# A change to a kernel

A Trainium2 kernel in raw Bass for eight cores. Each change is traced through the code before it is run; then its result is given, and at the end why.

## The inputs

From the reference program:

~~~python
D_MODEL = 1024
BATCH = 16
SEQ = 2048
DEPTH = 2
CHUNK = 64
D_PLE = 256
EPS = 1e-6
A_HEADS = 8
A_HEAD_DIM = 64
A_WIDTH = A_HEADS * A_HEAD_DIM
A_LEFT_CHUNKS = 8
A_BAND = (A_LEFT_CHUNKS + 1) * CHUNK
REL_MAX = 128
B_HEADS = 4
B_NOPE = 128
B_ROPE = 64
B_VDIM = 128
B_WIDTH = B_HEADS * B_VDIM
Q_LORA = 256
KV_LORA = 128
ROPE_THETA = 10000.0
Q_BLOCK = 128
MAX_POS_OFFSET = 4096
D_MIX = A_WIDTH + B_WIDTH
IN_SIZES = (A_WIDTH, A_WIDTH, A_WIDTH, A_WIDTH, Q_LORA, KV_LORA, B_ROPE, B_WIDTH)
D_IN = 4 * A_WIDTH + Q_LORA + KV_LORA + B_ROPE + B_WIDTH
kernel_name = "hybrid_chunked_relpos_mla_trunk"
def setup_inputs(seed: int = 0) -> dict:
    key = jax.random.key(seed)
    ks = jax.random.split(key, 20)
    f32 = jnp.float32
    nrm = lambda k, shape, fan_in: jax.random.normal(k, shape, f32) * (fan_in ** -0.5)
    gain = lambda k, shape: 1.0 + 0.05 * jax.random.normal(k, shape, f32)
    x = jax.random.normal(ks[0], (BATCH, SEQ, D_MODEL), f32)
    p = jax.random.normal(ks[1], (DEPTH, BATCH, SEQ, D_PLE), f32)
    offs = jax.random.randint(ks[2], (BATCH, 1), 0, MAX_POS_OFFSET, dtype=jnp.int32)
    positions = (jnp.arange(SEQ, dtype=jnp.int32)[None, :] + offs).astype(jnp.int32)
    return {
        "x": x,
        "p": p,
        "positions": positions,
        "norm_mix": gain(ks[3], (DEPTH, D_MODEL)),
        "w_in": nrm(ks[4], (DEPTH, D_MODEL, D_IN), D_MODEL),
        "rel_bias": 0.5 * jax.random.normal(ks[5], (DEPTH, A_HEADS, 2 * REL_MAX + 1), f32),
        "g_q": gain(ks[6], (DEPTH, Q_LORA)),
        "w_uq": nrm(ks[7], (DEPTH, Q_LORA, B_HEADS * (B_NOPE + B_ROPE)), Q_LORA),
        "g_kv": gain(ks[8], (DEPTH, KV_LORA)),
        "w_ukv": nrm(ks[9], (DEPTH, KV_LORA, B_HEADS * (B_NOPE + B_VDIM)), KV_LORA),
        "w_out": nrm(ks[10], (DEPTH, D_MIX, D_MODEL), D_MIX),
        "norm_ple": gain(ks[11], (DEPTH, D_MODEL)),
        "w_pe": nrm(ks[12], (DEPTH, D_PLE, D_MODEL), D_PLE),
        "w_pg": nrm(ks[13], (DEPTH, D_MODEL, D_MODEL), D_MODEL),
        "b_pg": 0.02 * jax.random.normal(ks[14], (DEPTH, D_MODEL), f32),
        "norm_final": gain(ks[15], (D_MODEL,)),
    }
~~~

## The kernel

This version passes the check below. Parts that the changes do not touch are left out, as marked.

~~~python
import contextlib
import numpy as np
import concourse.bass as bass
import concourse.mybir as mybir
from concourse.bass_utils import run_bass_kernel_spmd
F32 = mybir.dt.float32
BF16 = mybir.dt.bfloat16
I32 = mybir.dt.int32
AF = mybir.ActivationFunctionType
ALU = mybir.AluOpType
NCORES = 8
SEQ = 2048
# ... lines 13 to 22 left out
T_QA, T_KA, T_VA, T_GA, T_CQ, T_CKV, T_KR, T_GB = 0, 4, 8, 12, 16, 18, 19, 20
NTILE = 24
W1_ORDER = (16, 18, 20, 22, 8, 10, 4, 6, 0, 2, 12, 14)
SCORE_BANKS = (2, 3, 7)
# ... lines 27 to 31 left out
class Counts:
# ... lines 33 to 36 left out
    def up(self, name, *key):
        self.value[name] = self.value.get(name, 0) + 1
        self.when[(name,) + key] = self.value[name]
        return self.handles.get(name), 1
    def landed(self, name, *key):
        self.value[name] = self.value.get(name, 0) + 16
        self.when[(name,) + key] = self.value[name]
        return self.handles.get(name), 16
    def same(self, name, key, other):
        self.when[(name,) + key] = self.when[(name,) + other]
    def at(self, name, *key):
        return name, self.when[(name,) + key] if self.handles else 1
class NoInstruction:
    def then_inc(self, sem, n):
        return self
class Stream:
# ... lines 53 to 57 left out
    def wait_ge(self, name, value):
        if self.h is None or self.passed.get(name, 0) >= value:
            return
        self.passed[name] = value
        if self.next_wait is not None and self.next_wait[0] != name:
            self.h.wait_ge(self.counts.handles[self.next_wait[0]], self.next_wait[1])
        self.next_wait = (name, value)
# ... lines 65 to 76 left out
    def matmul(self, out, lhsT, rhs, start, stop, skip=False):
        return self.place(lambda h: h.matmul(out, lhsT=lhsT, rhs=rhs, start=start, stop=stop, skip_group_check=skip))
    def transpose(self, out, in_, ident):
        return self.place(lambda h: h.transpose(out, in_, ident))
    def act(self, out, in_, func, scale=1.0, bias=None):
        if bias is None:
            return self.place(lambda h: h.activation(out=out, in_=in_, func=func, scale=scale))
        return self.place(lambda h: h.activation(out=out, in_=in_, func=func, scale=scale, bias=bias))
    def tt(self, out, in0, in1, op):
        return self.place(lambda h: h.tensor_tensor(out=out, in0=in0, in1=in1, op=op))
# ... lines 87 to 101 left out
    def dma(self, out, in_):
        return self.place(lambda h: h.dma_start(out=out, in_=in_))
# ... lines 104 to 130 left out
class Pace:
# ... lines 132 to 137 left out
        self.ring = [0.0] * len(SCORE_BANKS)
        self.turn = 0
# ... lines 140 to 146 left out
    def on_act(self, after, us):
        self.act = max(self.act, after + self.LAG) + us
        return self.act + 0.1
    def on_dve(self, after, us):
        self.dve = max(self.dve, after + self.LAG) + us
        return self.dve + 0.1
# ... lines 153 to 157 left out
    def take_ring(self, free):
        self.ring[self.turn % len(self.ring)] = free
        self.turn += 1
# ... lines 161 to 167 left out
    def spend(self, pe, act, steps):
        for s in steps:
            kind = s[0]
            if kind == "z":
                _, l, _, tile, part = s
# ... lines 173 to 177 left out
                elif part == 1:
# ... lines 179 to 189 left out
                    elif T_KA <= tile < T_VA:
                        self.take_round(self.on_dve(self.pe, 0.7))
                    elif tile < T_KA:
                        self.take_round(max(self.on_act(self.pe, 0.6), self.on_dve(self.pe, 0.7)))
                    else:
                        self.take_round(self.on_dve(self.on_act(self.pe, 0.6), 0.7))
            elif kind in ("lsum", "xrow", "lrow", "absorb", "out"):
                self.pe = max(self.pe, self.next_round()) + {"lsum": 0.35, "absorb": 0.25, "out": 1.73}.get(kind, 0.15)
                us = {"lsum": 0.3, "absorb": 0.7, "out": 0.7}.get(kind)
                self.take_round(self.on_dve(self.pe, us) if us else self.on_act(self.pe, 0.3))
            elif kind in ("lq", "ltr", "xsum"):
                self.pe = max(self.pe, self.ring[self.turn % len(self.ring)]) + {"lq": 0.43, "ltr": 0.3, "xsum": 0.4}[kind]
                if kind == "ltr" or (kind == "lq" and s[3] % 2 == 0):
                    self.take_ring(self.on_act(self.pe, 0.6))
# ... lines 204 to 213 stand in the diff
                self.on_dve(0.0, 2.0)
            elif kind in ("xsq", "hcast"):
                self.on_act(0.0, 0.55)
            elif kind == "gsq":
                self.on_act(0.0, 0.55)
# ... lines 219 to 221 left out
    def when(self, s):
# ... lines 223 to 225 left out
        bank = self.ring[self.turn % len(self.ring)]
        return bank if s[0] == "scores" else max(bank, self.done[s])
# ... lines 228 to 299 left out
    after = [[] for _ in range(nu + 8)]
    last_a = max(k for k in range(nu) if units[k][0] == "a")
    for k, (kind, hh, j, last) in enumerate(units):
# ... lines 303 to 317 left out
def project_steps(l, n):
    def z(tile):
        act = 0.0 if tile == T_KR or T_KA <= tile < T_VA else 1.0 if l == 0 and T_CQ <= tile < T_CKV else 0.5
        return [(0.86, 0.0, [("z", l, n, tile, 0)]), (0.86, act, [("z", l, n, tile, 1)])]
    absorb = [(0.25, 0.0, [("absorb", l, kc)]) for kc in range(2)]
    one = absorb + [(0.0, 0.0, [("tables", l, 0)])] if l > 0 and n == 0 else []
    one += z(T_CQ) + z(T_CQ + 1) + z(T_CKV) + z(T_GB)
    one += [(0.3, 0.0, [("lsum", l, n)])] + z(T_GB + 1) + [(0.15, 0.2, [("lrow", l, n)] + ([("fills",)] if l == 0 and n == 0 else []))]
    one += z(T_GB + 2) + z(T_GB + 3)
# ... lines 327 to 351 stand in the diff
        if l == 0:
            more = {sums[0]: ("xsum", n + 1, 1), sums[1]: ("xsum", n + 1, 0), sums[1] + 1: ("xpow", l, n + 1), row: ("xrow", l, n + 1)}
            for c in range(4):
                more[squares[0] + c] = ("xsq", n + 1, 4 + c)
                more[squares[1] + c] = ("xsq", n + 1, c)
        else:
            more = {end - 46: ("xpow", l, n + 1), end - 43: ("xrow", l, n + 1)}
        for i, s in more.items():
            put[i] = (0.4 if s[0] == "xsum" else 0.1, 0.5 if s[0] == "xsq" else 0.2, s)
        if start:
            for k in range(12):
                steps[k + 1][2].append(("rope", 0, k) if k < 11 else ("sin", 0))
                steps[end - 32 + k][2].append(("rope", 1, k) if k < 11 else ("sin", 1))
            steps[end - 19][2].append(("bload", 0, 0))
# ... lines 366 to 436 left out
def plan():
    steps = [("begin",)] + [("xsq", 0, c) for c in range(4)] + [("xsum", 0, 0)] + [("xsq", 0, c) for c in range(4, 8)]
    steps += [("xsum", 0, 1), ("xpow", 0, 0), ("xrow", 0, 0)] + [("xout", 0, 0, c) for c in range(8)] + [("w0",)]
    for l in range(2):
        one, two = project_steps(l, 0)
        for _, _, s in one + two:
            steps += s
        for n in range(1, NG):
            ta, tb = attention_steps(l, n - 1)
            one, two = project_steps(l, n)
# ... lines 447 to 469 left out
def banks(steps):
    table = {}
    turn = [0, 0, 0, 0]
    wide = False
    def take(key, which, ring):
        table[key] = ring[turn[which] % len(ring)]
        turn[which] += 1
    for s in steps:
        kind = s[0]
        if kind == "z" and s[4] in (0, 2):
            wide = False
# ... lines 481 to 491 stand in the diff
                take(s + (1,), 0, ROUND_BANKS)
        elif kind in ("out", "gate", "grow", "frow"):
            if kind == "gate":
                wide = True
            if wide:
                take(s, 1, WIDE_BANKS)
            else:
                take(s, 0, ROUND_BANKS)
        elif kind == "emit":
            take(s, 2, EMB_BANKS)
    return table
def build_program():
    nc = bass.Bass("TRN2", target_bir_lowering=False)
    def din(name, shape, dt):
        return nc.dram_tensor(name, shape, dt, kind="ExternalInput").ap()
    def dscr(name, shape, dt):
        return nc.dram_tensor(name, shape, dt, kind="Internal").ap()
# ... lines 509 to 515 left out
    w_qr_d = din("w_qr", [2, 128, 2, 512], F32)
# ... lines 517 to 527 left out
    BANK = banks(PLAN)
    EMUL = {0: (0, 256, 128), 1: (0, 384, 0), 2: (128, 512, 0), 3: (256, 512, 0), 4: (0, 128, 256)}
    EMUL0 = {0: (0, 256, 128), 1: (128, 384, 128), 2: (256, 512, 128), 3: (384, 512, 128)}
    top = contextlib.ExitStack()
    def SB(name, shape, dt):
        return top.enter_context(nc.sbuf_tensor("sb_" + name, shape, dt))
    with top:
        PSA = top.enter_context(nc.psum_tensor("psa", [128, 8 * 512], F32))
        PS = [PSA[:, i * 512:(i + 1) * 512] for i in range(8)]
# ... lines 537 to 543 stand in the diff
        SG = SB("sg", [128, 3 * 2048], BF16)
        KA = SB("ka", [128, 4096], BF16)
        QA = SB("qa", [128, 4096], BF16)
        VA = SB("va", [128, 2, 4, 520], BF16)
        CKT = SB("ckt", [128, 5, 1024], BF16)
        CKV = SB("ckvt", [128, 20, 130], BF16)
        ONA = SB("ona", [128, 2048], BF16)
        ONB = SB("onb", [128, 2048], BF16)
        MX = SB("mx", [128, 8, 512], BF16)
        PTB = SB("pt", [128, 4096], BF16)
        SC = SB("sc", [128, 8192], BF16)
        CS = SB("cs", [128, 2, 512], F32)
        XS = SB("xs", [128, 4096], BF16)
        RB = SB("rb", [128, 2, 512], F32)
# ... lines 558 to 575 left out
        def scf(i):
            return SC[:, i * 1024:(i + 1) * 1024].bitcast(F32)
# ... lines 578 to 590 left out
        CQN = [ptv(6), ptv(7)]
# ... lines 592 to 651 left out
        STAT = {}
        turn = 0
# ... lines 654 to 660 left out
        def slab_before(l, n):
            return (l, n - 1) if n > 0 else (l - 1, NG - 1)
        C = Counts()
        def tensor_program(h):
            pe = Stream(h, C)
            free = {}
            def open_bank(bank):
                for ev in free.pop(bank, ()):
                    pe.wait_ge(*C.at(*ev))
# ... lines 670 to 689 left out
            def banded_scores(l, n, k, hh, ti, bank):
                c, half = hh // 2, hh % 2
                if k < 2:
                    if (l, n) == (0, 0):
                        pe.wait_ge(*C.at("gmem", "ckv"))
                    pe.wait_ge(*C.at("aproj", l, n, "qa", T_QA + 3))
                    pe.wait_ge(*C.at("dproj", l, n, T_QA + 3))
                tl = TILES[n][ti]
                for i, (j, q0, q1) in enumerate(tl):
                    ring = n % 2 if j >= 0 else (n + 1) % 2
                    a = ring * 2048 + c * 512 + j % 4 * 128
                    m = pe.matmul(PS[bank][:, q0 * 128:q1 * 128], KA[:, a:a + 128], qav[:, c, half, q0 * 128:q1 * 128], True, True)
                    if i == len(tl) - 1:
# ... lines 703 to 708 stand in the diff
                          True, False)
                pe.matmul(PS[bank][:, c0:SL], CKT[:, slot, 512 + jj * 128:512 + (jj + 1) * 128],
                          QB[:, q + 2048 + hh * 512 + c0:q + 2048 + (hh + 1) * 512], False, True).then_inc(*C.up("psc", l, n, k))
            def banded_values(l, n, k, hh, ti, state):
                if ti == 0:
                    state["left"] = [5 if n % NSL else q + 1 for q in range(4)]
                    open_bank(ACC_A)
                pe.wait_ge(*C.at("dmul", l, n, k))
                tl = TILES[n][ti]
                for j, q0, q1 in tl:
                    ring = n % 2 if j >= 0 else (n + 1) % 2
# ... lines 720 to 736 left out
            for s in PLAN:
                kind = s[0]
                if kind == "z":
                    _, l, n, tile, part = s
# ... lines 741 to 745 left out
                        free[bank] = [("aproj", l, n, "va", tile - T_VA)]
                    else:
                        zgroup(l, n, tile, range(part * 4, part * 4 + 4), bank)
                        free[bank] = [("dproj", l, n, tile)]
                        if T_CQ <= tile < T_CKV:
                            free[bank] = [("aproj", l, n, "cq", tile - T_CQ)]
                        elif T_QA <= tile < T_KA:
                            free[bank] = [("aproj", l, n, "qa", tile), ("dproj", l, n, tile)]
# ... lines 754 to 776 left out
                elif kind == "lsum":
# ... lines 778 to 780 left out
                    for j in range(4):
                        for i in range(2):
                            pe.wait_ge(*(C.at("dproj", l, n, "sq", i) if l > 0 else C.at("aproj", l, n, "sq", i)))
                            sq = SQ[:, i, :] if l > 0 else CQN[i]
                            pe.matmul(PS[bank][:, j:j + 1], sq[:, j * 128:(j + 1) * 128], ones_b[:, 0:1], i == 0, i == 1)
                    for j in range(4):
                        pe.wait_ge(*C.at("aproj", l, n, "sq", 2))
# ... lines 788 to 807 left out
                elif kind == "absorb":
                    _, l, kc = s
# ... lines 810 to 817 left out
                    m.then_inc(*C.up("plat", *s))
                    free[bank] = [("dproj",) + s]
                elif kind == "ltr":
# ... lines 821 to 823 left out
                    pe.wait_ge(*C.at("dproj", l, n, "ckt"))
                    for j in range(4):
                        m = pe.transpose(PSB[bank][:, j * 128:(j + 1) * 128], CKT[:, n % 5, j * 128:(j + 1) * 128], ident_b[:])
                    m.then_inc(*C.up("plat", *s))
                    free[bank] = [("aproj", l, n, "ckv")]
                elif kind == "lq":
                    _, l, n, hh = s
                    bank = BANK[s]
                    open_bank(bank)
                    pe.wait_ge(*C.at("dproj", "absorb", l, 1))
                    for kc in range(2):
                        pe.wait_ge(*C.at("dproj", l, n, "cqn", kc))
                        m = pe.matmul(PS[bank], wabs[:, kc, hh * 128:(hh + 1) * 128], CQN[kc], kc == 0, kc == 1)
                    m.then_inc(*C.up("plat", *s))
# ... lines 838 to 852 stand in the diff
                    bank = BANK[s]
                    open_bank(bank)
                    if u == "a":
                        banded_scores(l, n, k, hh, j, bank)
                    else:
                        latent_scores(l, n, k, hh, j, bank)
# ... lines 859 to 889 left out
                elif kind == "bmix":
# ... lines 891 to 894 left out
                    pe.wait_ge(*C.at("aproj", "btail", l, n, hh))
# ... lines 896 to 898 left out
                elif kind == "out":
# ... lines 900 to 903 left out
                    for kc in range(8):
                        pe.wait_ge(*C.at(f"wo{kc // 2}", l))
# ... lines 906 to 965 left out
        def scalar_program(h):
# ... lines 967 to 970 left out
            turn = 0
            def gate(l, n, tile, bank, f):
# ... lines 973 to 975 left out
                ac.act(scf(f), PS[bank], AF.Tanh, 0.5).then_inc(*C.up("aproj", l, n, "tanh", tile))
                tanh_read[f] = ("dproj", l, n, tile)
            def row_copy(s, m, bank):
# ... lines 979 to 982 left out
                ac.act(RWO[0:m, w, :], PS[bank][0:m, 0:128], AF.Copy).then_inc(*C.up("arow", *s))
                rows_sent[w] = (f"row{w}",) + s
            for s in PLAN:
# ... lines 986 to 1008 left out
                elif kind == "xrow":
                    if s == ("xrow", 0, 0):
                        ac.wait_ge(*C.at("prow", *s))
                        ac.act(RB[:, 0, :], PS[BANK[s + (0,)]], AF.Copy).then_inc(*C.up("arow", *s))
                    else:
                        row_copy(s, 4, BANK[s + (0,)])
                elif kind == "z":
                    _, l, n, tile, part = s
                    bank = BANK["z", l, n, tile]
                    if part == 0:
                        continue
                    if part == 2:
                        j = tile - T_VA
                        if n == 0:
                            ac.wait_ge(*C.at("gmem", "va", l))
                        ac.wait_ge(*C.at("pz", l, n, tile))
                        ac.act(VA[:, n % 2, j, :].rearrange("p (h d) -> p h d", d=65)[:, :, 0:64],
                               PS[bank].rearrange("p (h d) -> p h d", d=64), AF.Copy).then_inc(*C.up("aproj", l, n, "va", j))
                    elif T_QA <= tile < T_KA:
                        ac.wait_ge(*C.at("pz", l, n, tile))
                        ac.act(qav[0:64, tile - T_QA, 0, :], PS[bank][0:64, :], AF.Copy).then_inc(
# ... lines 1030 to 1035 stand in the diff
                            ac.wait_ge(*C.at("aproj", l, n, "cq", i))
                            ac.act(CQN[i], scf(2 + i), AF.Square).then_inc(*C.up("aproj", l, n, "sq", i))
                    elif tile == T_CKV:
                        ac.wait_ge(*C.at("dproj", l, n, tile))
                        ac.act(ptv(5), scf(4), AF.Square).then_inc(*C.up("aproj", l, n, "sq", 2))
                    elif tile >= T_GB or T_GA <= tile < T_CQ:
                        gate(l, n, tile, bank, turn % 2)
                        turn += 1
                elif kind == "lrow":
                    if s == ("lrow", 0, 0):
                        for g in range(2):
                            ac.wait_ge(*C.at("prow", *s, g))
                            ac.act(scf(7) if g == 0 else RB[:, 1, :], PS[BANK[s + (g,)]], AF.Copy).then_inc(*C.up("arow", *s, g))
                    else:
                        row_copy(s, 8, BANK[s + (0,)])
                elif kind == "ltr":
                    _, l, n = s
# ... lines 1053 to 1058 stand in the diff
                        for k in range(4):
                            ac.wait_ge(*C.at(f"rope1_{k}", 2))
                    ac.wait_ge(*C.at("plat", *s))
                    a = n % 2 * 4096 + hh * 512
                    ac.act(QB[:, a:a + 512], PS[BANK[s]], AF.Copy).then_inc(*C.up("aproj", l, n, "qb", hh))
                elif kind == "scores":
# ... lines 1065 to 1073 left out
                elif kind == "btail":
                    o = s[3] % 2
                    ac.wait_ge(*C.at("ptail", *s))
                    ac.act(ONB[:, 1024 + o * 512:1024 + (o + 1) * 512], PSB[BANK[s]][:, 0:512], AF.Copy).then_inc(*C.up("aproj", *s))
                elif kind == "hcast":
                    _, l, n, c = s
                    ac.wait_ge(*C.at("dwide", "out", l, n, c))
                    ac.act(hb2(n % 2, c), hch(HBUF[l][n], c), AF.Copy, gple[:, l, c:c + 1]).then_inc(*C.up("awide", *s))
# ... lines 1082 to 1100 left out
                elif kind == "frow":
# ... lines 1102 to 1104 left out
                    ac.act(RB[:, 1, :], PS[BANK[s]], AF.Copy).then_inc(*C.up("arow", *s))
        def vector_program(h):
            dv = Stream(h, C)
            rows_landed = {}
            def rope_angle(i, k):
# ... lines 1110 to 1115 left out
                if k == 0:
                    dv.wait_ge(*(C.at("dpar") if i == 0 else C.at("arope", 0)))
                    dv.wait_ge(*C.at(f"pos{i}", i))
                    dv.ts(a0, pos, invf[:, 0:1], ALU.mult).then_inc(*C.up("drope", i, k))
                elif k == 1:
                    dv.ts(ki, a0, float(1 / (2 * np.pi)), ALU.mult).then_inc(*C.up("drope", i, k))
                elif k == 2:
                    dv.stt(a0, ki, -TWO_PI_HI, a0, ALU.mult, ALU.add).then_inc(*C.up("drope", i, k))
                elif k == 3:
                    dv.stt(a0, ki, -TWO_PI_LO, a0, ALU.mult, ALU.add).then_inc(*C.up("drope", i, k))
                elif k == 4:
                    dv.ts(kf, a0, PI, ALU.is_gt, -2 * PI, ALU.mult).then_inc(*C.up("drope", i, k))
                elif k == 6:
                    dv.ts(kf, a0, -PI, ALU.is_lt, 2 * PI, ALU.mult).then_inc(*C.up("drope", i, k))
                elif k == 8:
                    dv.ts(a1, a0, PI / 2, ALU.add).then_inc(*C.up("drope", i, k))
                elif k == 9:
                    dv.ts(kf, a1, PI, ALU.is_gt, -2 * PI, ALU.mult).then_inc(*C.up("drope", i, k))
                elif k == 10:
                    dv.tt(a1, a1, kf, ALU.add).then_inc(*C.up("drope", i, k))
# ... lines 1136 to 1151 left out
                dv.wait_ge(*C.at("aproj", l, n, "tanh", tile))
                dv.stt(out, scf(f), 1.0, PS[bank], ALU.add, ALU.mult).then_inc(*C.up("dproj", l, n, tile))
# ... lines 1154 to 1167 left out
            turn = 0
            for at, s in enumerate(PLAN):
# ... lines 1170 to 1204 left out
                elif kind == "xout":
# ... lines 1206 to 1213 left out
                    dv.stt(hbv(n % 2, c), xstage(l, n, c), gmix[:, l, c:c + 1], rb, ALU.mult, ALU.mult).then_inc(*C.up("dnorm", l, n, c))
                elif kind == "z":
                    _, l, n, tile, part = s
# ... lines 1217 to 1219 left out
                    if T_CQ <= tile < T_CKV:
                        if l > 0:
                            i = tile - T_CQ
                            dv.wait_ge(*C.at("aproj", l, n, "cq", i))
                            dv.tt(SQ[:, i, :], scf(2 + i), scf(2 + i), ALU.mult).then_inc(*C.up("dproj", l, n, "sq", i))
                    elif tile == T_CKV:
                        dv.wait_ge(*C.at("pz", l, n, tile))
                        dv.copy(scf(4), PS[bank]).then_inc(*C.up("dproj", l, n, tile))
                    elif tile == T_KR:
                        if (l, n) != (0, 0):
                            dv.wait_ge(*C.at("dproj", *slab_before(l, n), "qr", 1, 1))
                        dv.wait_ge(*C.at("cs0", l, n))
                        dv.wait_ge(*C.at("pz", l, n, tile))
                        dv.tt(scf(5)[0:64, :], PS[bank][0:64, :], CS[0:64, 0, :], ALU.mult).then_inc(*C.up("dproj", l, n, "kr", 0))
                        dv.wait_ge(*C.at("cs1", l, n))
                        dv.tt(scf(6)[0:64, :], PS[bank][64:128, :], CS[64:128, 1, :], ALU.mult).then_inc(*C.up("dproj", l, n, tile))
                    elif T_KA <= tile < T_VA:
# ... lines 1237 to 1243 left out
                        dv.copy(KA[:, a:a + 512], PS[bank]).then_inc(*C.up("dproj", l, n, tile))
                    elif tile < T_KA:
# ... lines 1246 to 1248 left out
                        dv.copy(qav[64:128, tile, 1, :], PS[bank][64:128, :]).then_inc(*C.up("dproj", l, n, tile))
# ... lines 1250 to 1252 left out
                elif kind == "lsum":
# ... lines 1254 to 1256 left out
                    dv.ts(rcs[:, k, 0:4], src[:, 0:4], 1.0 / 256, ALU.mult, EPS, ALU.add).then_inc(*C.up("dstat", *s, 0))
                    dv.ts(rcs[:, k, 4:8], src[:, 4:8], 1.0 / 128, ALU.mult, EPS, ALU.add).then_inc(*C.up("dstat", *s))
                elif kind == "lnorm":
# ... lines 1260 to 1262 left out
                    for i in range(2):
                        dv.wait_ge(*(C.at("arow", *r, 0) if first else C.at(f"in{ROW[r][0]}_0", *r)))
                        dv.stt(CQN[i], scf(2 + i), gq[:, l, i:i + 1], scf(7), ALU.mult, ALU.mult).then_inc(*C.up("dproj", l, n, "cqn", i))
                    dv.wait_ge(*C.at("dproj", l, n, T_CKV))
                    dv.wait_ge(*(C.at("arow", *r, 1) if first else C.at(f"in{ROW[r][0]}_1", *r)))
                    dv.stt(CKT[:, n % 5, 0:512], scf(4), gkv[:, l, 0:1], RB[:, 1, :], ALU.mult, ALU.mult).then_inc(
                        *C.up("dproj", l, n, "ckt"))
                elif kind == "absorb":
                    dv.wait_ge(*C.at("plat", *s))
                    dv.copy(wabs[:, s[2], :], PS[BANK[s]]).then_inc(*C.up("dproj", *s))
                elif kind == "krt":
                    _, l, n, h0 = s
                    dv.wait_ge(*C.at("dproj", l, n, T_KR))
                    dv.tt(CKT[h0:h0 + 64, n % 5, 512:1024], scf(5)[0:64, :], scf(6)[0:64, :], ALU.add).then_inc(
                        *C.up("dproj", l, n, "krt", h0))
                elif kind == "lq" and s[3] % 2 == 1:
                    _, l, n, hh = s
                    a = n % 2 * 4096 + hh * 512
                    if (l, n) == (0, 1):
                        for k in range(4):
# ... lines 1283 to 1294 stand in the diff
                        if n < 2:
                            dv.wait_ge(*C.at("gmem", "qb", l, n))
                        dv.tt(QB[h0:h0 + 64, a:a + 512], scf(5)[h0:h0 + 64, :], scf(6)[h0:h0 + 64, :], ALU.add).then_inc(
                            *C.up("dproj", l, n, "qr", pp, k2))
                elif kind == "scores":
                    if UNITS[s[2]][s[3]][0] == "a":
# ... lines 1301 to 1304 left out
                elif kind == "values":
# ... lines 1306 to 1308 left out
                    if u == "a" and last:
# ... lines 1310 to 1314 left out
                        dv.tt(ONA[:, :].rearrange("p (q d) -> p q d", d=512)[:, :, hh * 64:(hh + 1) * 64], ov[:, :, 0:64],
                              bc_last(r, 64), ALU.mult).then_inc(*C.up("dacc", l, n, "a", hh))
                    elif u == "b" and j in (4 * t + 1, 4 * t + 3):
# ... lines 1318 to 1327 left out
                        dv.tt(ONB[:, a:a + 256].rearrange("p (q d) -> p q d", d=128), ov[:, :, 0:128], bc_last(r, 128),
                              ALU.mult).then_inc(*C.up("dacc", l, n, "b", hh, g))
                    while unmasked:
                        mask(*unmasked.pop(0)[1:])
                elif kind == "atail":
                    _, l, n, c = s
                    if (l, n) != (0, 0):
                        dv.wait_ge(*C.at(f"mx{c}", *slab_before(l, n)))
# ... lines 1336 to 1338 left out
                    dv.stt(MX[:, c, :], PSB[BANK[s]][:, 0:512], 0.5, SG[:, c * 512:(c + 1) * 512], ALU.mult, ALU.mult).then_inc(
                        *C.up("dmix", l, n, c))
                elif kind == "bmix":
                    _, l, n, hh = s
                    a = (1 + n % 2) * 2048 + hh * 512
                    if (l, n) != (0, 0):
                        dv.wait_ge(*C.at(f"mx{4 + hh}", *slab_before(l, n)))
                    dv.wait_ge(*C.at("ptail", *s))
                    dv.stt(MX[:, 4 + hh, :], PS[BANK[s]], 0.5, SG[:, a:a + 512], ALU.mult, ALU.mult).then_inc(*C.up("dmix", l, n, 4 + hh))
                elif kind == "out":
# ... lines 1349 to 1352 left out
                    dv.tt(hch(b, c), PS[BANK[s]], hch(b, c), ALU.add).then_inc(*C.up("dwide", *s))
                elif kind == "gstat":
                    _, l, n = s
                    dv.wait_ge(*C.at("psum", "gsum", l, n, 7))
                    dv.ts(rcs[:, STAT[s], 0:4], PS[6 if n == 0 else 7][:, 0:4], 1.0 / DM, ALU.mult, EPS, ALU.add).then_inc(
                        *C.up("dstat", *s))
                elif kind == "gate":
# ... lines 1360 to 1363 left out
                    dv.tt(utf(c % 2), PS[BANK[s]], rbp(n % 2), ALU.mult).then_inc(*C.up("dwide", *s))
                elif kind == "emit":
# ... lines 1366 to 1369 left out
                    dv.stt(utf(2 + c % 2), utf(c % 2), 1.0, PS[BANK[s]], ALU.add, ALU.mult).then_inc(*C.up("dwide", *s))
                    dv.wait_ge(*C.at("dwide", *s))
                    dv.stt(hch(b, c), utf(2 + c % 2), 0.5, hch(b, c), ALU.mult, ALU.add).then_inc(*C.up("dwide", "h", l, n, c))
                elif kind == "fstat":
                    _, l, n = s
                    dv.wait_ge(*C.at("psum", "fsum", l, n, 7))
                    to = rs1[:, n, :] if l == 0 else rcs[:, STAT[s], 0:4]
                    dv.ts(to, PS[6][:, 0:4], 1.0 / DM, ALU.mult, EPS, ALU.add).then_inc(*C.up("dstat", *s))
                elif kind == "final":
# ... lines 1379 to 1382 left out
                    dv.stt(hc, hc, gfin[:, c:c + 1], RB[:, 1, :], ALU.mult, ALU.mult).then_inc(*C.up("dwide", *s))
        def pool_program(h):
# ... lines 1385 to 1389 left out
            def pow_rows(s, src, ready):
# ... lines 1391 to 1395 left out
                po.tt(RWC[:, w, 0:src.shape[1]], src, nhalf[:, 0:src.shape[1]], ALU.pow).then_inc(*C.up("gpow", *s))
                before[0] = C.at("gpow", *s)
                rows_used[w] = s
            def input_weights(l, tiles):
                for a in tiles:
# ... lines 1401 to 1407 left out
                            po.wait_ge(*C.at("pwide", "out", 0, 1, 7))
                    po.dma(W1[:, a:a + 2, :], w_in_d[l, :, a:a + 2, :]).then_inc(*C.landed("w1_%d" % (a // 2), l))
            def second_slab(c):
                po.dma(xstage(0, 1, c), x_d[0, 1, :, c, :]).then_inc(*C.landed(xstage_sem(0, 1, c), "sq", 0, 1, c))
                C.same(xstage_sem(0, 1, c), ("use", 0, 1, c), ("sq", 0, 1, c))
            def latent_weights(l):
# ... lines 1414 to 1420 stand in the diff
                kind = s[0]
                if kind == "begin":
                    alone()
                    po.fill(ident_f[:], 1.0).then_inc(*C.up("gmem", "i0"))
                    before[0] = C.at("gmem", "i0")
# ... lines 1426 to 1441 left out
                elif kind == "w0":
# ... lines 1443 to 1449 left out
                    po.dma(wuv[:], w_uv_d[0]).then_inc(*C.landed("wuv", 0))
                elif kind == "xpow":
                    _, l, n = s
                    if (l, n) == (0, 0):
                        r = rcs[:, STAT["xsum", 0, 0], 0:4]
                        po.wait_ge(*C.at("dstat", "xsum", 0, 1))
                        alone()
                        po.tt(r, r, nhalf[:, 0:4], ALU.pow).then_inc(*C.up("gpow", "xrow", 0, 0))
# ... lines 1458 to 1462 left out
                elif kind == "fills":
                    for i in range(2):
                        alone()
                        po.fill(VA[:, i, :, :], 1.0).then_inc(*C.up("gmem", "va", 0))
# ... lines 1467 to 1482 left out
                elif kind == "lsum":
                    _, l, n = s
                    if (l, n) == (0, 0):
# ... lines 1486 to 1488 left out
                        po.tt(r, r, nhalf[:, :], ALU.pow).then_inc(*C.up("gpow", "lrow", 0, 0))
# ... lines 1490 to 1511 left out
                elif kind == "w2":
                    _, l, part = s
# ... lines 1514 to 1532 left out
                elif kind == "w1":
# ... lines 1534 to 1538 left out
                    else:
                        po.dma(wuv[:], w_uv_d[1]).then_inc(*C.landed("wuv", 1))
                elif kind == "pads":
# ... lines 1542 to 1559 left out
                    for i in range(2):
                        alone()
                        po.fill(VA[:, i, :, :], 1.0).then_inc(*C.up("gmem", "va", 1))
                        before[0] = C.at("gmem", "va", 1)
        def sync_program(h):
# ... lines 1565 to 1567 left out
            def load_x(l, n, c, use):
# ... lines 1569 to 1571 left out
                sp.dma(xstage(l, n, c), src).then_inc(*C.landed(xstage_sem(l, n, c), use, l, n, c))
            def send_row(s, m, outs):
# ... lines 1574 to 1578 left out
                sp.dma(rows_d[i * 8:i * 8 + m, :], RWO[0:m, w, :]).then_inc(*C.landed(f"row{w}", *s))
                sp.wait_ge(*C.at(f"row{w}", *s))
                for k, out in enumerate(outs):
                    sp.dma(out, spread_rows(i, k)).then_inc(*C.landed(f"in{w}_{k}", *s))
                row_turn[i] = ((w, s), len(outs))
            for s in PLAN:
                kind = s[0]
                if kind == "begin":
                    sp.dma(par[:], par_d).then_inc(*C.landed("par", 0))
                    for k in range(4):
# ... lines 1589 to 1591 left out
                        d.then_inc(*C.landed(f"x0_{k}", "sq", 0, 0, c))
# ... lines 1593 to 1595 left out
                    sp.dma(MXf[:, 0:1024].bitcast(I32),
                           bass.AP(pos_d.tensor, pos_d[0, 0:1].offset, [[SL, 4], [0, 32], [1, SL]])).then_inc(*C.landed("pos0", 0))
                    sp.dma(PTB[:, 1024:2048].bitcast(I32),
                           bass.AP(pos_d.tensor, pos_d[1, 0:1].offset, [[SL, 4], [0, 32], [1, SL]])).then_inc(*C.landed("pos1", 1))
                elif kind == "sin" and s[1] == 0:
                    sp.wait_ge(*C.at("drope", 0, "neg"))
                    tab, neg = ONB[0:32, :].bitcast(F32), MXf[0:32, 3072:4096].bitcast(F32)
                    for q in range(4):
                        sp.dma(CS[q * 32:(q + 1) * 32, 0, :], tab[:, 512:1024]).then_inc(*C.landed("cs0", 0, 0))
                    for q in range(4):
                        sp.dma(CS[q * 32:(q + 1) * 32, 1, :], neg if q % 2 == 0 else tab[:, 0:512]).then_inc(*C.landed("cs1", 0, 0))
                elif kind == "ropeout":
                    i = s[1]
                    tab = (ONB[:, :] if i == 0 else QB[:, 4096:6144]).bitcast(F32)
                    neg = (MXf[:, 3072:4096] if i == 0 else KA[:, 2048:3072]).bitcast(F32)
                    sp.wait_ge(*C.at("drope", i, "neg"))
                    for k in range(4):
# ... lines 1613 to 1618 stand in the diff
                        sp.wait_ge(*C.at("dproj", l, n - 1, "turn", 1, 1))
                    elif l > 0:
                        sp.wait_ge(*C.at("plat", "absorb", 1, 1))
                    sp.wait_ge(*C.at(f"rope{n // 4}_{n % 4}", 2))
                    sp.dma(CS[:, 0, :], bass.AP(rope_d.tensor, rope_d[n, 0:1, 0:1].offset, [[0, 4], [SL, 32], [1, SL]])).then_inc(
                        *C.landed("cs0", l, n))
                    sp.dma(CS[:, 1, :], bass.AP(rope_d.tensor, rope_d[n, 32:33, 0:1].offset, [[0, 2], [SL, 64], [1, SL]])).then_inc(
                        *C.landed("cs1", l, n))
                elif kind == "bload":
# ... lines 1628 to 1632 left out
                    sp.dma(SG[:, 4096:6144].bitcast(F32), extb_d[l].rearrange("p h c -> p (h c)")[:, g * 1024:(g + 1) * 1024]).then_inc(
# ... lines 1634 to 1667 left out
                elif kind in ("atail", "bmix"):
# ... lines 1669 to 1672 left out
                    sp.dma(mix_d[n, :, c, :], MX[:, c, :]).then_inc(*C.landed(f"mx{c}", l, n))
                elif kind == "mload":
# ... lines 1675 to 1685 left out
                    sp.dma(mxall(b), mix_d[n].rearrange("p c t -> p (c t)")).then_inc(*C.landed(f"mi{b}", l, n))
# ... lines 1687 to 1726 left out
        C.value = {}
# ... lines 1728 to 1746 left out
def _host_inputs(x, p, positions, norm_mix, w_in, rel_bias, g_q, w_uq, g_kv, w_ukv, w_out,
# ... lines 1748 to 1761 left out
    qr = uq[:, :, :, 128:192]
# ... lines 1763 to 1796 left out
~~~

## The check

Each version is built for the chip and then run in the instruction-level simulator with its race detector on. The run must end, and the outputs must be finite and agree with the reference within bounds. A version can fail by a data race, a semaphore race, a deadlock, NaN or inf, wrong values, a read of memory that it has not written, or a refusal by the build. The simulator fills memory that was never written with NaN and refuses most reads of bytes that still belong to an earlier tile.

## Change 1, to the kernel above

~~~diff
--- before.py
+++ after.py
@@ -204,10 +204,10 @@
                 else:
                     self.take_ring(self.on_dve(self.pe, 0.7 if kind == "lq" else 0.2))
             elif kind == "lr":
-                for _ in range(2):
-                    self.pe = max(self.pe, self.ring[self.turn % len(self.ring)]) + 0.43
-                    self.take_ring(self.on_dve(self.pe, 0.7))
-                self.on_dve(self.dve, 1.2)
+                self.pe = max(self.pe, self.ring[self.turn % len(self.ring)]) + 0.43
+                self.take_ring(self.on_act(self.pe, 0.6))
+            elif kind == "lturn":
+                self.on_dve(0.0, 1.3)
             elif kind in ("krt", "xout"):
                 self.on_dve(0.0, 0.65)
             elif kind == "lnorm":
@@ -327,25 +327,26 @@
     start = l == 0 and n == 0
     one += absorb if start else z(T_KR)
     lq = [[(0.43, 0.5 * (1 - hh % 2), [("lq", l, n, hh)])] for hh in range(4)]
-    lr = [[(0.86, 0.0, [("lr", l, n, pp)])] for pp in range(2)]
+    lr = [[(0.43, 0.6, [("lr", l, n, pp)])] for pp in range(2)]
     free = lambda *s: [(0.0, 0.0, list(s))]
+    lturn = [[free(("lturn", l, n, pp, i)) for i in range(2)] for pp in range(2)]
     krt = [free(("krt", l, n, 64 * i)) for i in range(2)]
     va = [[(1.73, 0.5, [("z", l, n, T_VA + j, 2)])] for j in range(4)]
     k, q, g = ([z(a + c) for c in range(4)] for a in (T_KA, T_QA, T_GA))
     ltr = [(0.3, 0.5, [("ltr", l, n)])]
     norm, tables = free(("lnorm", l, n)), free(("tables", l, n + 1)) if n < NG - 1 else []
     if start:
-        two = va[0] + va[1] + norm + va[2] + va[3] + k[0] + ltr + k[1] + lq[0] + lq[1] + k[2] + lq[2] + lq[3] + z(T_KR) + krt[0] + krt[1]
-        two += k[3] + lr[0] + q[0] + q[1] + lr[1] + q[2] + q[3] + g[0] + g[1] + g[2] + g[3]
+        two = va[0] + va[1] + norm + va[2] + va[3] + k[0] + ltr + k[1] + lq[0] + lr[0] + lr[1] + k[2] + lq[1] + lq[2] + z(T_KR) + krt[0] + krt[1]
+        two += lq[3] + k[3] + lturn[0][0] + q[0] + lturn[0][1] + q[1] + lturn[1][0] + q[2] + lturn[1][1] + q[3] + g[0] + g[1] + g[2] + g[3]
     else:
         two = va[0] + krt[0] + va[1] + krt[1] + norm + va[2] + va[3]
-        two += k[0] + ltr + k[1] + lq[0] + lq[1] + k[2] + lq[2] + lq[3] + k[3] + lr[0] + q[0] + q[1] + lr[1] + tables + q[2] + q[3]
-        two += g[0] + g[1] + g[2] + g[3]
+        two += k[0] + ltr + k[1] + lq[0] + lr[0] + lr[1] + k[2] + lq[1] + lq[2] + k[3] + lturn[0][0] + lq[3] + q[0]
+        two += lturn[0][1] + q[1] + lturn[1][0] + q[2] + lturn[1][1] + q[3] + g[0] + tables + g[1] + g[2] + g[3]
     steps, cut = one + two, len(one)
     if n + 1 < NG:
         end = len(steps)
         if start:
-            squares, sums, row, out = (end - 35, end - 26), (end - 30, end - 21), end - 18, (end - 13, end - 9)
+            squares, sums, row, out = (end - 37, end - 26), (end - 30, end - 21), end - 18, (end - 13, end - 9)
         else:
             squares, sums, row, out = (end - 56, end - 46), (end - 50, end - 40), end - 36, (end - 26, end - 10)
         put = {out[c // 4] + c % 4: (0.0, 0.0, ("xout", l, n + 1, c)) for c in range(8)}
@@ -481,11 +482,8 @@
             take(("z",) + s[1:4], 0, ROUND_BANKS)
         elif kind in ("lsum", "absorb"):
             take(s, 0, ROUND_BANKS)
-        elif kind in ("scores", "atail", "btail", "bmix", "lq", "ltr", "xsum"):
+        elif kind in ("scores", "atail", "btail", "bmix", "lq", "lr", "ltr", "xsum"):
             take(s, 3, SCORE_BANKS)
-        elif kind == "lr":
-            take(s + (0,), 3, SCORE_BANKS)
-            take(s + (1,), 3, SCORE_BANKS)
         elif kind in ("xrow", "lrow"):
             take(s + (0,), 0, ROUND_BANKS)
             if s[:3] == ("lrow", 0, 0):
@@ -537,7 +535,7 @@
         PSB = [PSA[:, i * 512:(i + 1) * 512].bitcast(BF16) for i in range(8)]
         W1 = SB("w1", [128, NTILE, 1024], BF16)
         wabs = SB("wabs", [128, 2, 512], BF16)
-        wqr = SB("wqr", [128, 2, 512], BF16)
+        wqr = SB("wqr", [128, 2, 256], BF16)
         wuv = SB("wuv", [128, 512], BF16)
         HB = SB("hb", [128, 2 * 4096], BF16)
         QB = SB("qb", [128, 2 * 4096], BF16)
@@ -703,6 +701,7 @@
                         m.then_inc(*C.up("psc", l, n, k))
             def latent_scores(l, n, k, hh, j, bank):
                 t, b = n % NSL, n % 2
+                pe.wait_ge(*C.at("dproj", l, n, "qr", 1, 1))
                 c0 = max(0, j - 4 * t) * 128
                 slot, jj, q = (n - t + j // 4) % 5, j % 4, b * 4096
                 pe.matmul(PS[bank][:, c0:SL], CKT[:, slot, jj * 128:(jj + 1) * 128], QB[:, q + hh * 512 + c0:q + (hh + 1) * 512],
@@ -838,15 +837,13 @@
                     free[bank] = [("aproj", l, n, "qb", hh) if hh % 2 == 0 else ("dproj", l, n, "qb", hh)]
                 elif kind == "lr":
                     _, l, n, pp = s
+                    bank = BANK[s]
+                    open_bank(bank)
                     pe.wait_ge(*C.at("wqr", l))
-                    for k2 in range(2):
-                        bank = BANK[s + (k2,)]
-                        open_bank(bank)
-                        a = k2 * 256 + pp * 128
-                        for kc in range(2):
-                            m = pe.matmul(PS[bank], wqr[:, kc, a:a + 128], CQN[kc], kc == 0, kc == 1)
-                        m.then_inc(*C.up("plat", *s, k2))
-                        free[bank] = [("dproj", l, n, "turn", pp, k2)]
+                    for kc in range(2):
+                        m = pe.matmul(PS[bank], wqr[:, kc, pp * 128:(pp + 1) * 128], CQN[kc], kc == 0, kc == 1)
+                    m.then_inc(*C.up("plat", *s))
+                    free[bank] = [("aproj", l, n, "straight", pp)]
                 elif kind == "scores":
                     _, l, n, k = s
                     u, hh, j, _ = UNITS[n][k]
@@ -1030,6 +1027,8 @@
                             *C.up("aproj", l, n, "qa", tile))
                     elif T_CQ <= tile < T_CKV:
                         i = tile - T_CQ
+                        if (l, n) != (0, 0):
+                            ac.wait_ge(*C.at("dproj", *slab_before(l, n), "turn", 1, 1))
                         ac.wait_ge(*C.at("pz", l, n, tile))
                         ac.act(scf(2 + i), PS[bank], AF.Copy).then_inc(*C.up("aproj", l, n, "cq", i))
                         if l == 0:
@@ -1053,6 +1052,11 @@
                     ac.wait_ge(*C.at("plat", *s))
                     ac.act(CKV[:, n % 5 * 4:n % 5 * 4 + 4, 0:128], PSB[BANK[s]][:, 0:512].rearrange("p (j d) -> p j d", d=128),
                            AF.Copy).then_inc(*C.up("aproj", l, n, "ckv"))
+                elif kind == "lr":
+                    _, l, n, pp = s
+                    ac.wait_ge(*C.at("dproj", l, n, "ckt"))
+                    ac.wait_ge(*C.at("plat", *s))
+                    ac.act(scf(2 + pp), PS[BANK[s]], AF.Copy).then_inc(*C.up("aproj", l, n, "straight", pp))
                 elif kind == "lq" and s[3] % 2 == 0:
                     _, l, n, hh = s
                     if (l, n) == (0, 1):
@@ -1283,12 +1287,15 @@
                             dv.wait_ge(*C.at(f"rope1_{k}", 2))
                     dv.wait_ge(*C.at("plat", *s))
                     dv.copy(QB[:, a:a + 512], PS[BANK[s]]).then_inc(*C.up("dproj", l, n, "qb", hh))
-                elif kind == "lr":
-                    _, l, n, pp = s
-                    dv.wait_ge(*(C.at("dproj", l, n, "krt", 64) if pp == 0 else C.at("dproj", l, n, "qr", 0, 1)))
-                    for k2 in range(2):
-                        dv.wait_ge(*C.at("plat", *s, k2))
-                        dv.tt(scf(5 + k2), PS[BANK[s + (k2,)]], CS[:, k2, :], ALU.mult).then_inc(*C.up("dproj", l, n, "turn", pp, k2))
+                elif kind == "lturn":
+                    _, l, n, pp, part = s
+                    if part == 0:
+                        dv.wait_ge(*(C.at("dproj", l, n, "krt", 64) if pp == 0 else C.at("dproj", l, n, "qr", 0, 1)))
+                        dv.wait_ge(*C.at("aproj", l, n, "straight", pp))
+                        dv.tt(scf(5), scf(2 + pp), CS[:, 0, :], ALU.mult).then_inc(*C.up("dproj", l, n, "turn", pp, 0))
+                        dv.wait_ge(*C.at("swap", l, n, pp, 3))
+                        dv.tt(scf(6), scf(4 + 3 * pp), CS[:, 1, :], ALU.mult).then_inc(*C.up("dproj", l, n, "turn", pp, 1))
+                        continue
                     dv.wait_ge(*C.at("dproj", l, n, "turn", pp, 1))
                     for k2 in range(2):
                         h0, a = k2 * 64, n % 2 * 4096 + 2048 + (2 * pp + k2) * 512
@@ -1414,7 +1421,7 @@
                 uq, uk = absorb_src(l)
                 po.dma(uq, w_qn_d[l].rearrange("p h d -> p (h d)")).then_inc(*C.landed("uq", l))
                 po.dma(uk, w_uk_d[l].rearrange("p h d -> p (h d)")).then_inc(*C.landed("uk", l))
-                po.dma(wqr[:, :, :], w_qr_d[l]).then_inc(*C.landed("wqr", l))
+                po.dma(wqr[:, :, :], w_qr_d[l, :, :, 0:256]).then_inc(*C.landed("wqr", l))
             rows_used = [None, None]
             masked = 0
             for s in PLAN:
@@ -1613,6 +1620,12 @@
                         p = slice(k * 32, (k + 1) * 32)
                         for r, src in ((0, tab[p, 512:1024]), (1, neg[p, :]), (2, tab[p, 0:512])):
                             sp.dma(rope_d[i * 4 + k, r * 32:(r + 1) * 32, :], src).then_inc(*C.landed(f"rope{i}_{k}", r))
+                elif kind == "lr":
+                    _, l, n, pp = s
+                    sp.wait_ge(*C.at("aproj", l, n, "straight", pp))
+                    for k in range(4):
+                        to, of = k * 32, (k ^ 1) * 32
+                        sp.dma(scf(4 + 3 * pp)[to:to + 32, :], scf(2 + pp)[of:of + 32, :]).then_inc(*C.landed("swap", l, n, pp, k))
                 elif kind == "tables":
                     _, l, n = s
                     if n > 0:
~~~

### Trace

1. Hunks in order.
- `Pace`: "lr" is now one ring turn freed by ACT, and "lturn" costs DVE time.
- `project_steps`: both `lr` steps move up next to `lq[0]`, four `lturn` steps are added, `tables` moves after `g[0]`, and `squares` starts at end-37.
- `banks`: one bank key `s` per "lr", taken from (2, 3, 7).
- `wqr`: 512 columns become 256, so its allocation shrinks.
- `latent_scores`: a wait on "qr", 1, 1.
- PE "lr": two matmuls into one bank, which frees on `("aproj", l, n, "straight", pp)`.
- ACT cq copy: a wait on the previous slab's turn 1, 1.
- ACT "lr": PSUM to `scf(2 + pp)`.
- DVE "lturn": part 0 multiplies, part 1 adds into QB.
- Pool: loads `w_qr_d[l, :, :, 0:256]`.
- Sync "lr": four 32-partition DMAs from `scf(2+pp)` to `scf(4+3*pp)`, semaphore "swap".

2. Step lists. Start `two` had 4+1+2+1+2+2+2+2+2+2+2+1+4+1+4+8 = 40 entries. It now has 44, the four extra being lturn. From the end: ltr -37, k1 -36/-35, lq0 -34, lr0 -33, lr1 -32, krt -25/-24, lturn00 -20, lturn11 -11. The xsq group lands on -37 to -34, and its xsum at -30 still follows it. The buffers that xsq and the second rope table's arithmetic use are in omitted lines, so no aliasing claim is made about them.

3. Could a new wait point forward and deadlock? ACT "lr" waits for "ckt" (`norm`, earlier) and `plat` (same step). Sync waits for "straight" of the same step. DVE lturn waits for krt 64, which comes earlier in both branches (-24 before -20 in the start one), then for straight and swap. In the ordinary slab `tables` follows lturn11, so its wait on turn 1, 1 does not hold back the swaps of that slab. The start slab's `tables` placement is not printed. No cycle is visible.

4. Is the mathematics kept? Previously columns 256 onward gave the rotated projection, multiplied by `CS[:, 1, :]`. Table 1 holds `neg if q % 2 == 0 else tab[:, 0:512]` in 32-row blocks, so the sign is in the table and the partner is the other 32-row block of the same head. With `of = (k ^ 1) * 32`, blocks 0, 1, 2, 3 read from 1, 0, 3, 2. That is the same partner. The host line that builds the rotated weights is omitted, but the sign table leaves this reading.

5. Is `scf(2)` or `scf(3)` overwritten too early? lnorm reads them in the `"cqn"` instructions before the `"ckt"` one on DVE, and ACT waits for "ckt". The squares that read them also precede lsum, and hence lnorm. For the next slab, ACT waits for turn 1, 1 before the cq copy. That closes reuse, provided that each turn really follows its swap.

6. Is `scf(4)` or `scf(7)` clobbered? `scf(4)` is last read by lnorm, and the swap follows straight, which follows ckt. The ACT square into `ptv(5)` precedes straight on ACT. The next T_CKV copy is on DVE, after lturn. `scf(7)` is rewritten by the next lrow, which hangs on lsum, then sq, then cq, and cq now waits for turn 1, 1. It closes by that chain.

7. Are the operands legal? `scf(2+pp)`, `CS` and `scf(6)` are F32 in SBUF and start at partition 0. The DMAs move SBUF to SBUF with a plain leading partition slice. The Pool DMA casts F32 to BF16, which the Trainium skill, under "DMA: Bandwidth & Descriptors", ties to the GpSimd queue, where it is. `wqr[:, kc, pp*128:(pp+1)*128]` ends at 256, within the new width.

8. PSUM: each lr takes one bank, and `free[bank]` names the straight copy, the only reader. The next `open_bank` waits for it. Latent scores wait for qr 1, 1. lq3 still precedes q3 in both branches, so the banded wait on `T_QA + 3` also covers QB.

9. The "swap" counts. `landed` adds 16 to the one name "swap" per DMA. `pp` and `k` are only keys of the count, not part of the semaphore's name. For (0, 0): pp 0 records 16, 32, 48, 64, and pp 1 records 80, 96, 112, 128. DVE waits for `C.at("swap", l, n, 0, 3)`, which is swap >= 64, and later for swap >= 128. For (0, 1) the values are 192 and 256, and the last of pp 1 in each slab is always base+128.

10. Can pp 1's DMAs be in flight before pp 0's have landed? Sync issues four DMAs, then waits only for `C.at("aproj", l, n, "straight", 1)`, then issues four more. Straight 1 needs ckt and lr1's matmuls. lr1 opens another bank and reads wqr and CQN. Nothing in that chain waits for "swap". The only waiter is DVE in lturn part 0, placed after krt and several tiles later, and no step between lr0 and lr1 depends on it. lr0 and lr1 are neighbours in the list, so up to eight DMAs are outstanding on one semaphore.

11. Does the common queue save it? "DMA: Bandwidth & Descriptors" in the Trainium skill says that completion is not FIFO per issuing engine, and that a wait on a semaphore shared by two DMAs in flight can pass before the earlier has fully landed. A DMA on 32 partitions runs on 16 engines, each of which posts its own +1. So 64 can be made up of, say, 60 from pp 0 and 4 from pp 1, while part of `scf(4)` has not landed. DVE would then read `scf(4 + 3 * pp)` for pp 0 early. The wait for pp 1 is sound, since 128 needs all eight.

12. Does the printed kernel separate such groups elsewhere? Names such as `row{w}`, `in{w}_{k}`, `mx{c}` and `rope{i}_{k}` put concurrent DMAs on different semaphores. Four DMAs share cs0, but the shown waits take the last one's count. The swap wait for pp 0 is an intermediate count with later increments unordered against it.

13. Weighing. Buffer reuse, banks, arithmetic and step order close on printed lines. The fault is structural and recurs in every slab: the wait for the first pair's swap can be met by increments of the second pair's swap. The stale read of `scf(4)` is its consequence and depends on timing, whereas the mixed count on "swap" is there on any schedule. The forecast is a semaphore race on "swap", ahead of a data race on `scf(4)`.

Verdict before the run: it fails with a semaphore race (chance of passing: 9 in 100).

### Result

The version failed with a semaphore race.

~~~text
SemaphoreRace: DVE (I-17499) waits for semaphore $170 s_swap >= 64, which can be met by SP (I-21467) (incremented it to 16), SP (I-21468) (incremented it to 32), SP (I-21469) (incremented it to 48), SP (I-21470) (incremented it to 64) and also by SP (I-21471) (incremented it to 80), SP (I-21472) (incremented it to 96), SP (I-21473) (incremented it to 112), SP (I-21474) (incremented it to 128): on hardware the wait may pass after either.
~~~

## Trying a fix

Steps 9 to 11 found it: DVE's `s_swap >= 64` is the pair-0 wait, increments to 64 are its own four DMAs, and those to 80 through 128 are pair 1's. Each pair needs its own semaphore name, which keeps both pairs' DMAs free to overlap.

~~~diff
--- before.py
+++ after.py
@@ -1294,5 +1294,5 @@
                         dv.wait_ge(*C.at("aproj", l, n, "straight", pp))
                         dv.tt(scf(5), scf(2 + pp), CS[:, 0, :], ALU.mult).then_inc(*C.up("dproj", l, n, "turn", pp, 0))
-                        dv.wait_ge(*C.at("swap", l, n, pp, 3))
+                        dv.wait_ge(*C.at(f"swap{pp}", l, n, 3))
                         dv.tt(scf(6), scf(4 + 3 * pp), CS[:, 1, :], ALU.mult).then_inc(*C.up("dproj", l, n, "turn", pp, 1))
                         continue
@@ -1626,5 +1626,5 @@
                     for k in range(4):
                         to, of = k * 32, (k ^ 1) * 32
-                        sp.dma(scf(4 + 3 * pp)[to:to + 32, :], scf(2 + pp)[of:of + 32, :]).then_inc(*C.landed("swap", l, n, pp, k))
+                        sp.dma(scf(4 + 3 * pp)[to:to + 32, :], scf(2 + pp)[of:of + 32, :]).then_inc(*C.landed(f"swap{pp}", l, n, k))
                 elif kind == "tables":
                     _, l, n = s
~~~

Each slab adds 64 to `swap0` and 64 to `swap1`, and each wait takes its group's last count. The next slab's swaps follow its cq copies, which wait for turn 1, 1, so their increments come after both waits. One more semaphore is used; the handles are likely made from the counted names. A fault in the moved xsq steps or the start slab's table load could still show, which lowers the chance somewhat. Chance of passing: 86 in 100.

The patched version passed the check.

The run confirms that a name for each pair clears the race and that no second fault shows on this check; the patched version was not run on a chip. It cures the fault and adds no wait: both pairs' DMAs may still overlap, at the price of one more semaphore. The forecast guessed at the left-out lines that make the handles; the new names were accepted.

## Why change 1 failed

A wait for a count of DMA increments is safe only if each increment that it did not count is ordered after the wait, or after the increments that it counted. The second pair's were ordered after neither. The Trainium skill's "DMA: Bandwidth & Descriptors" gives the chip's side: completions are not FIFO per issuing engine. A chip could read part of `scf(4)` before it landed and give wrong rotated queries.

Before the change no DMA stood here: DVE multiplied `PS[BANK[s + (k2,)]]` after waiting for PE's own "plat" increments.

The trace in hindsight. The trace's forecast was right, and by the real cause. Steps 9 to 11 decided it, and they hold; step 11's "60 from pp 0 and 4 from pp 1" adds to 64 and is possible.

Step 5's "The squares that read them also precede lsum" holds for both layers: for l > 0 those squares are a DVE `dv.tt`, and the PE `lsum` waits for them as it does for the ACT ones.

Step 4 rested on the omitted host line and step 3 on the unprinted place of the start slab's `tables`; step 2 left the omitted buffers of `xsq` open. The pass of the patched version supports steps 4 to 8 in the simulator only.

To carry over. When a change adds several DMAs that share one semaphore name, check whether a later group's increments are ordered after the wait on an earlier group's count, or after the increments that this wait counts; either order is enough, and a race remains only where there is neither. A key in the bookkeeping does not make a separate semaphore.
